# A change to a kernel

A Trainium2 kernel in raw Bass. Each change is traced through the code before it is run; then its result is given, and at the end why.

## The inputs

From the reference program:

~~~python
D_MODEL = 1024
BATCH = 1
SEQ = 2048
DEPTH = 1
DEC_BATCH = 8
DEC_SEQ = 8
PAST_LEN = 4096
PAGE_SIZE = 128
N_MIXERS = 4
W_GRP = D_MODEL // N_MIXERS
D_IN = 9 * W_GRP
LRU_HEADS = 4
LRU_HD = W_GRP // LRU_HEADS
LRU_CONV = 4
LRU_C = 8.0
SCONV_W = 3
S5_CH = 16
S5_GROUPS = W_GRP // S5_CH
S5_STATE = 64
ATT_HEADS = 4
HEAD_DIM = W_GRP // ATT_HEADS
PATTERNS = ((128, 1), (512, 4), (2048, 16))
MAX_WINDOW = 2048
Q_BLK = 128
REL_BUCKETS = 32
REL_MAX_DIST = 2048
N_GROUPS = 4
EXP_PER_GROUP = 8
N_EXPERTS = N_GROUPS * EXP_PER_GROUP
TOP_K = 2
D_EXPERT = 512
MOE_BLK = 128
EPS = 1e-6
NEG = -1e30
kernel_name = 'hybrid_parallel_groups_decode_step'
~~~

The reference program's inputs, by name, type and shape:

~~~text
x_prompt: float32 [1, 2048, 1024]
x_sample: float32 [8, 8, 1024]
c_prompt: float32 [1, 1024]
c_sample: float32 [8, 1024]
state_lru_h: float32 [1, 8, 256]
state_lru_conv: float32 [1, 8, 3, 256]
state_sconv: float32 [1, 8, 2, 256]
state_s5_re: float32 [1, 8, 16, 64]
state_s5_im: float32 [1, 8, 16, 64]
cache_win_k: float32 [1, 8, 2048, 4, 64]
cache_win_v: float32 [1, 8, 2048, 4, 64]
rel_bias: float32 [32, 4]
mod_w: float32 [1, 1024, 6144]
mod_b: float32 [1, 6144]
norm_mix: float32 [1, 1024]
norm_ffn: float32 [1, 1024]
w_in: float32 [1, 1024, 2304]
lru_conv_w: float32 [1, 4, 256]
lru_conv_b: float32 [1, 256]
lru_wa: float32 [1, 4, 64, 64]
lru_ba: float32 [1, 256]
lru_wx: float32 [1, 4, 64, 64]
lru_bx: float32 [1, 256]
lru_lambda: float32 [1, 256]
sconv_w: float32 [1, 3, 256]
s5_log_dt: float32 [1, 16]
s5_a_re: float32 [1, 16, 64]
s5_a_im: float32 [1, 16, 64]
s5_b_re: float32 [1, 16, 64, 16]
s5_b_im: float32 [1, 16, 64, 16]
s5_c_re: float32 [1, 16, 16, 64]
s5_c_im: float32 [1, 16, 16, 64]
s5_d: float32 [1, 256]
s5_glu_w: float32 [1, 256, 512]
s5_glu_b: float32 [1, 512]
q_norm: float32 [1, 64]
k_norm: float32 [1, 64]
out_norm: float32 [1, 1024]
w_out: float32 [1, 1024, 1024]
router_g_w: float32 [1, 1024, 4]
router_g_b: float32 [1, 4]
router_e_w: float32 [1, 1024, 32]
router_e_b: float32 [1, 32]
moe_w_gate: float32 [1, 32, 1024, 512]
moe_w_up: float32 [1, 32, 1024, 512]
moe_w_down: float32 [1, 32, 512, 1024]
~~~

## The kernel

This version passes the check below. Parts that the changes do not touch are left out, as marked.

~~~python
from contextlib import ExitStack
import numpy as np
import concourse.bass as bass
from concourse import mybir
F32 = mybir.dt.float32
I32 = mybir.dt.int32
ALU = mybir.AluOpType
ACT = mybir.ActivationFunctionType
AX = mybir.AxisListType
P = 128
D = 1024
KT = D // P
TP = 2048
NB, NS = 8, 8
# ... lines 15 to 58 left out
SECOND = ["att_exp", "att_max", "att_o", "att_pT", "att_ptA", "att_ptV", "att_pv", "att_s", "dest_ready", "g_mm",
# ... lines 60 to 72 left out
def build(nc, A, O):
    with ExitStack() as ctx:
        sems = {}
        def S(name):
            name = AGAIN.get(name, name)
            if name not in sems:
                sems[name] = ctx.enter_context(nc.semaphore(name))
            return sems[name]
        def linker(eng, name):
            count = [0]
            def link(ins):
                count[0] += 1
                ins.then_inc(S(name), 1)
                eng.wait_ge(S(name), count[0])
            return link
        arena = ctx.enter_context(nc.sbuf_tensor("arena", [P, 53200], F32))
        top = [0]
        def take(n, at=None):
            if at is None:
                at = top[0]
                top[0] += n
            assert at + n <= 53200, (at, n)
            return arena[:, at:at + n]
        bank = [ctx.enter_context(nc.psum_tensor(f"bank{i}", [P, 512], F32)) for i in range(8)]
        ident = take(P)
        ones = take(P)
        jmat = take(P)
        vec = take(NV)
        modT = take(16 * 9).rearrange("p (k b) -> p k b", b=9)
        sc1 = take(8 * 9).rearrange("p (k b) -> p k b", b=9)
        sm = take(400)
# ... lines 104 to 109 stand in the diff
        s5_at = top[0]
        s5p = take(16 * 16).rearrange("p (n g) -> p n g", n=16)
        s5b = take(4 * 256).rearrange("p (n g c) -> p n g c", n=4, g=16)
        pwr = take(9 * 16).rearrange("p (d g) -> p d g", g=16)
        pwi = take(9 * 16).rearrange("p (d g) -> p d g", g=16)
        rot = take(2 * 9 * 16).rearrange("p (r d g) -> p r d g", r=2, g=16)
        ff_at = top[0]
        ff = take(GH * 9 * 16).rearrange("p (g d c) -> p g d c", g=GH, d=9)
        toep = take(GH * P).rearrange("p (g m) -> p g m", g=GH)
        emat_at = top[0]
        emat = take(GH * P).rearrange("p (g m) -> p g m", g=GH)
        emat2 = take(GH * P).rearrange("p (g m) -> p g m", g=GH)
        hfin_at = top[0]
        hfin = take(272)
        hfin_p = hfin[:, 0:16]
        hfin_s = hfin[:, 16:144].rearrange("p (g b) -> p g b", g=16)
        h_at = top[0]
        hT = take(KT * T).rearrange("p (k t) -> p k t", k=KT)
        w_at = top[0]
        wz = take(3 * 1024).rearrange("p (n k m) -> p n k m", n=3, k=KT)
        zst = take(2 * T).rearrange("p (n t) -> p n t", n=2)
        m_at = top[0]
        BW = 2144
        buf = [take(BW) for _ in range(9)]
        m_end = top[0]
        wqkv = take(6144, w_at).rearrange("p (k n) -> p k n", k=KT)
        gain = take(512, w_at + 6144)
        qks = take(3 * 512, emat_at).rearrange("p (n c) -> p n c", n=3)
        v_at = top[0]
        vst = take(2 * 256).rearrange("p (n c) -> p n c", n=2)
        ksq = [take(512, w_at + 6656), take(512, emat_at + 3 * 512)]
        tst = take(512).rearrange("p (n c) -> p n c", n=4)
        kss = take(24).rearrange("p (n h) -> p n h", n=3)
        t1 = take(1024, s5_at).rearrange("p (h k) -> p h k", h=4)
        t2 = take(2048, s5_at + 1024).rearrange("p (h k) -> p h k", h=4)
        tabc = take(3088, s5_at)
        tabs = tabc
        rbx = take(4, s5_at + 3088)
        top[0] = s5_at + 3072
        grow = take(3072).rearrange("p (n d) -> p n d", n=3)
        ts = take(2056, s5_at + 3072)
        mw = take(48).rearrange("p (n h) -> p n h", n=12)
        hsel = take(4)
        so = take(64)
        sst = take(4)
        assert top[0] <= h_at
# ... lines 156 to 162 stand in the diff
        sss = take(1288, kc_at + 5120)
        qb = take(512, kc_at + 6408).rearrange("p (b n m) -> p b n m", b=NB, n=2)
        vc_at = top[0]
        xt = take(2 * 1024).rearrange("p (n d) -> p n d", n=2)
        x1 = take(2 * 1024).rearrange("p (n d) -> p n d", n=2)
        h2 = take(2 * 1024).rearrange("p (n d) -> p n d", n=2)
        h2T = take(2 * 1024).rearrange("p (n k t) -> p n k t", n=2, k=KT)
        vc = take(2 * 2560, vc_at).rearrange("p (n k c) -> p n k c", n=2, k=10)
        vn = take(512, vc_at + 5120).rearrange("p (b c) -> p b c", b=2)
        spp = take(1288, vc_at + 5632)
        sov = take(256, vc_at + 6920)
        spt = take(11 * P).rearrange("p (n m) -> p n m", n=11)
        rw = take(288).rearrange("p (k n) -> p k n", k=KT)
        rb = take(36)
        lgT = take(P)
        fold = take(36)
        osq = take(256)
        nrow = take(1024)
        assert top[0] <= m_at
        top[0] = m_at
# ... lines 183 to 193 left out
        assert top[0] <= 53200
# ... lines 195 to 197 left out
        top[0] = rt_at
# ... lines 199 to 207 left out
        payf = take(NT * 8, top[0] - NT * 8).rearrange("p (i k w) -> p i k w", i=NT, k=2)
# ... lines 209 to 214 left out
        assert top[0] <= kc_at
# ... lines 216 to 223 left out
        top[0] = s5_at
# ... lines 225 to 234 left out
        cur_at = top[0]
# ... lines 236 to 238 left out
        assert top[0] <= h_at
# ... lines 240 to 262 left out
        sk2_d = dram("sk2_d", (4, P, L2))
        sk3_d = dram("sk3_d", (4, NS, L3))
        att_d = dram("att_d", (2, TP, 264))
        smp_d = dram("smp_d", (NB, 4, NS, 64))
        h2_d = dram("h2_d", (T, D))
        tok_d = dram("tok_d", (P * NBLK, 4), I32)
        tok_v = tok_d.rearrange("(p b) w -> p b w", p=P)
        def zc(i, *cs):
            return [("z", i, c) for c in (cs or range(5))]
        def tile(i):
            return ([("qkv", i)] if i < NT else []) + ([("qkn", i - 1)] if 1 <= i <= NT else []) + ([("qkt", i - 2)] if i >= 2 else [])
        SCHEDULE = [("mod",), ("norm1",), *(("z", i, c) for c in range(3) for i in range(2)), ("modp", 0),
                    *(("z", i, c) for c in range(3, 5) for i in range(2)), ("s5par",), *zc(2), ("modp", 1), ("s5tab", 0), *zc(3),
                    ("s5prep", 0), *zc(4, 0, 1), ("s5a", 0, 0), *zc(4, 2), ("s5a", 0, 1), *zc(4, 3), ("s5a", 0, 2),
                    *zc(4, 4), *zc(5, 0), ("s5a", 0, 3), *zc(5, 1, 2), ("s5b", 0), *zc(5, 3, 4), *zc(6, 0), ("s5c", 0), ("s5tab", 1),
                    *zc(6, 1, 2, 3, 4), *zc(7, 0), ("s5prep", 1), *zc(7, 1, 2, 3), ("s5a", 1, 0), *zc(7, 4), *zc(8, 0), ("s5a", 1, 1),
                    *zc(8, 1), ("s5a", 1, 2), *zc(8, 2), ("s5a", 1, 3), *zc(8, 3, 4), ("s5b", 1), *zc(9, 0, 1, 2), ("s5c", 1),
                    *zc(9, 3, 4), *zc(10, 0, 1, 2), ("gluy",), *zc(10, 3, 4), ("tabl",), ("glu", 0), *zc(11, 0, 1), ("wq",), *zc(11, 2, 3, 4), ("glu", 1),
                    ("gluo",), ("sqC",), *tile(0), *tile(1), ("tab",), ("outC",), ("Ac", 0), *tile(2), ("outCn",), ("A", 0), ("Aw", 0), ("Ac", 1),
# ... lines 282 to 288 stand in the diff
                k0 = max(n - 1, 0)
                BLOCKS.append((0, c, n, k0, range(k0, n + 1)))
            for r in range(4):
                BLOCKS.append((1, c, r, c, range(4 * r, 4 * r + c + 1)))
        NU = 4 * len(BLOCKS)
        def unit(u):
            pair = [("au", u), ("au", u + 1)] if u % 2 == 0 else []
# ... lines 296 to 302 stand in the diff
            if hf < 2:
                for f, first in (("sS", 5), ("sV", 18)):
                    for p in range(2):
                        if 0 <= n - first - 6 * p < 3:
                            out.append((f, 2 * hf + p, n - first - 6 * p))
                if n == 13:
                    out += [("sB", hf), ("sE", hf)]
                if 15 <= n < 18:
                    out.append(("sT", hf, n - 15))
            return out
        def tiles(i, j):
            out = [[("pe", i - 1, 1), ("x", i - 1), ("m1", i + 1)],
                   [("m2", i + 1), ("l", i - 2), ("mx", i + 1), ("xt", i)],
                   [("m3", i + 1)],
                   [("n3", i - 1), ("l2", i - 2)],
                   [("pe", i, 0), ("ma", i + 2), ("st", i - 1)],
                   [("mo", i + 1)],
                   [("t", i - 1, 0)],
                   [("t", i - 1, 1)]][j]
# ... lines 322 to 396 left out
        def keys(rr, n, block):
# ... lines 398 to 402 left out
        def att_rows(block):
            ps, c, b, k, vt = BLOCKS[block]
            if ps:
                return att_d[1, 4 * QB * c:4 * QB * (c + 1)].rearrange("(m r) x -> r m x", r=4)[b]
            return att_d[0, QB * b:QB * b + QB]
# ... lines 408 to 422 left out
        def _(sp):
# ... lines 424 to 500 left out
            def bar(step, n):
# ... lines 502 to 509 left out
            def tabl(step):
                sp.wait_ge(S("s5_y"), 2)
                sp.wait_ge(S("s5_fin"), 2)
                sp.dma_start(tabc[0:33], A["tabc"]).then_inc(S("ld_tab"), 16)
                sp.dma_start(rbx[0:33], A["rbx"]).then_inc(S("ld_tab"), 16)
            def tab(step, n):
                if n == 0:
                    sp.wait_ge(S("tab_done"), 1)
                    sp.dma_start(tab_d, tabs[64:68]).then_inc(S("st_tab"), 16)
                if n == 1:
                    sp.wait_ge(S("st_tab"), 16)
                    for h in range(4):
                        row = tab_d[h:h + 1]
                        sp.dma_start(sk1_d[h], row[:, 0:L1].broadcast_to([P, L1])).then_inc(S("st_skew"), 16)
                        sp.dma_start(sk2_d[h], row[:, L1:L1 + L2].broadcast_to([P, L2])).then_inc(S("st_skew"), 16)
                        sp.dma_start(sk3_d[h], row[:, L1 + L2:].broadcast_to([8, L3])).then_inc(S("st_skew"), 16)
                if n == 2:
                    sp.wait_ge(S("st_skew"), 16 * 12)
                    for h in range(4):
# ... lines 529 to 534 stand in the diff
                        sp.dma_start(t1raw[:, h, :], bass.AP(tensor=sk1_d.tensor, offset=h * P * L1 + 127, ap=[[L1 - 1, P], [1, 256]])).then_inc(S("ld_t1"), 16)
                sp.wait_ge(S("st_qkT"), 32 * min(4 * c + 4, NT - 1) + 16 * (c == 4))
                sp.dma_start(qkT[:, 0:2, t0:t0 + w], qkT_d[0:2, :, t0:t0 + w].rearrange("n p t -> p n t")).then_inc(S(f"ld_q{c}"), 16)
                if c == 4:
                    sp.dma_start(kT_s, qkT_d[2:4, :, t0:t0 + w].rearrange("n p t -> p n t")).then_inc(S(f"ld_q{c}"), 16)
                if c < 4:
                    for q in range(2):
                        sp.wait_ge(S(f"st_v{q}"), 16 * (2 * c + 2))
                    v = O["v"][t0:t0 + w]
                    sp.dma_start(kT[:, 0:2 * TP].rearrange("p (c m) -> p c m", c=8)[:, :, QB * c:QB * c + QB],
                                 kT_d[:, :, QB * c:QB * c + QB]).then_inc(S(f"ld_q{c}"), 16)
                    for r in range(4):
                        sp.dma_start(v1[BK * r:BK * r + BK, 4 * c:4 * c + 4], v.rearrange("(b m r) c -> r m b c", m=BK, r=4)[r]).then_inc(S(f"ld_q{c}"), 16)
                    sp.dma_start(v2.rearrange("p (r n) c -> p r n c", n=4)[:, :, c], v.rearrange("(p r) c -> p r c", r=4)).then_inc(S(f"ld_q{c}"), 16)
            def att_out(step, u):
# ... lines 550 to 556 stand in the diff
            def row_att(step, i):
                t0 = i * P
# ... lines 559 to 566 stand in the diff
                    sp.wait_ge(S("st_smp"), 32)
                    for b in range(NB):
                        sp.dma_start(od[8 * b:8 * b + 8, i % 2].rearrange("p (h c) -> p h c", h=4),
                                     smp_d[b].rearrange("h s c -> s h c")).then_inc(S("ld_od"), 16)
            def row_in(step, i):
                r, t0 = rows(i), i * P
                if i >= 2:
                    sp.wait_ge(S("prj_mm"), 2 * (i - 1))
                sp.dma_start(mixl[:, i % 2, :, 0:r], mix_d[:, :, t0:t0 + r].rearrange("k p t -> p k t")).then_inc(S(f"ld_mix{i % 2}"), 16)
            def row_x(step, i):
                r, t0 = rows(i), i * P
                if i < 2:
                    sp.wait_ge(S("smp_o"), 2)
                else:
                    sp.wait_ge(S("x1_ready"), i - 1)
                sp.dma_start(xt[0:r, i % 2], A["x"][t0:t0 + r]).then_inc(S(f"ld_xt{i % 2}"), 16)
            def sample_rows(out, c, done):
                rows_of = mod_d[1:9, c * D:(c + 1) * D]
                sp.dma_start(out, rows_of.unsqueeze(1).broadcast_to([NB, NS, D])).then_inc(S(done), 16)
# ... lines 586 to 633 left out
            run({"mod": mod, "modp": modp, "z": z, "wq": wq, "qkv": qkv, "qkt": qkt, "tabl": tabl, "tabs": tab, "ldq": ldq, "bar": bar,
# ... lines 635 to 637 left out
        def _(pool):
# ... lines 639 to 726 left out
                pool.wait_ge(S("st_y5"), 16 * 2 * CL)
                for j in range(2):
                    pool.dma_start(buf[j][:, 0:T], y5_d[j]).then_inc(S("ld_glu"), 16)
            def out(step):
                row = {"outAn": 0, "outBn": 2, "outCn": 4}[step[0]]
                pool.wait_ge(S("out_normed"), OUTN[step[0][:-1]])
                for j in range(2):
                    pool.dma_start(mix_d[row + j], buf[OUTS[step[0][3]][j]][:, 0:T]).then_inc(S("st_mixd"), 16)
            def bar(step, n):
                if n == 1:
                    pool.wait_ge(S("st_mix"), 16 * 16)
                    pool.wait_ge(S("st_mixd"), 16 * 6)
                barrier(pool)(step, n)
            def smp(step):
                def keys(b):
                    if b >= 2:
                        pool.wait_ge(S("smp_s"), b - 1)
                    pool.dma_start(kc[:, b % 2], A["kc"][b]).then_inc(S(f"ld_kc{b % 2}"), 16)
# ... lines 745 to 750 stand in the diff
                    for b in range(4):
                        for h in range(4):
                            p0 = 32 * b + 8 * h
                            pool.dma_start(ts[p0:p0 + 8, :], bass.AP(tensor=sk3_d.tensor, offset=h * 8 * L3 + 7,
                                                                     ap=[[L3 - 1, 8], [1, 2056]])).then_inc(S("ld_ts"), 16)
                    pool.dma_start(hsel, A["hsel"]).then_inc(S("ld_ts"), 16)
# ... lines 757 to 763 stand in the diff
                pool.dma_start(rb[0:1], A["rb"]).then_inc(S("ld_wo"), 16)
                link(pool.memset(lgT, 0.0))
                link(pool.memset(lgT[96:P], 1.0))
                link(pool.tensor_copy(fold[0:HB], ident[0:HB, 0:36]))
                link(pool.tensor_copy(fold[HB:P], ident[HB:P, HB:HB + 36]))
                pool.sem_inc(S("fold_ready"), 1)
                pool.wait_ge(S("fold_ready"), 1)
                pool.dma_start(fold[HB + 36:HB + 37], A["rb"]).then_inc(S("ld_wo"), 16)
                pool.dma_start(nrow, A["nffn"].broadcast_to([P, D])).then_inc(S("ld_rows"), 16)
                values(6)
                values(7)
                pool.wait_ge(S("smp_exp"), 2)
                pool.dma_start(wo, A["w_out"]).then_inc(S("ld_wo"), 16)
                for q, c in enumerate((2, 4, 3)):
                    pool.dma_start(grow[:, q], mod_d[0:1, c * D:(c + 1) * D].broadcast_to([P, D])).then_inc(S("ld_rows"), 16)
            def rinit(step):
                pool.wait_ge(S("att_pT"), NU)
                pool.wait_ge(S("att_pv"), NU)
# ... lines 782 to 859 left out
            run({"gluo": gluo, "Ac": conv, "Aw": decay, "As": scan, "B": sconv, "outA": outA, "s5prep": s5prep, "s5c": s5_out, "gluy": gluy, "outAn": out, "outBn": out, "outCn": out,
                 "bar": bar, "smp": smp, "rinit": rinit, "sc": scatter, "moe": moe})
        @block.scalar
        def _(act):
# ... lines 864 to 868 left out
            def s5par(step):
                act.wait_ge(S("ld_s5"), 32)
                link(act.activation(s5p[:, 3], s5p[:, 2], ACT.Exp))
                act.sem_inc(S("s5_step"), 1)
                act.wait_ge(S("s5_ang"), 1)
                link(act.activation(s5p[:, 6], s5p[:, 4], ACT.Exp))
                link(act.activation(s5p[:, 13], s5p[:, 4], ACT.Exp, scale=float(CL)))
                link(act.activation(sm[:, 4:6], sm[:, 2:4], ACT.Exp))
# ... lines 877 to 879 left out
            def norm1(step):
# ... lines 881 to 888 left out
                def rstd(*cs):
                    for c in cs:
                        t0, w = CHUNKS[c]
                        act.wait_ge(S("norm1_mm"), c + 1)
                        link(act.activation(rst1[:, t0:t0 + w], bank[SUMB[c]][:, 0:w], ACT.Ln, bias=eps_c, scale=1.0 / D))
                    t = slice(CHUNKS[cs[0]][0], CHUNKS[cs[-1]][0] + CHUNKS[cs[-1]][1])
                    link(act.activation(rst1[:, t], rst1[:, t], ACT.Exp, scale=-0.5))
                    act.sem_inc(S("norm1_rstd"), len(cs))
                def affine(c):
# ... lines 898 to 900 left out
                    for k in range(AFK):
                        link(act.activation(hT[:, k, t0:t0 + w], hT[:, k, t0:t0 + w], ACT.Identity,
                                            bias=modT[:, k, 0:1], scale=1.0))
# ... lines 904 to 943 left out
            def lru(step, j):
# ... lines 945 to 947 left out
                for q, (dst, b) in enumerate(((buf[3], "ba"), (buf[0], "bx"))):
                    for c, (t0, w) in enumerate(CHUNKS):
                        n = base[step] + 5 * q + c
                        act.wait_ge(S("mx_full"), n + 1)
                        link(act.activation(dst[:, t0:t0 + w], mx(n)[:, 0:w], ACT.Sigmoid, bias=V(b, j)))
                        act.sem_inc(S(f"mx_free{n % RB}"), 1)
            def decay(step, j):
                act.wait_ge(S("mixer_done"), done_before("Aw", j))
                link(act.activation(buf[2][:, 0:T], buf[3][:, 0:T], ACT.Exp, scale=sm[:, 14 + j:15 + j]))
                link(act.activation(buf[3][:, 0:T], buf[3][:, 0:T], ACT.Tanh, scale=sm[:, 8 + j:9 + j]))
                link(act.activation(buf[1][:, 0:T], buf[3][:, 0:T], ACT.Sqrt, scale=-1.0))
# ... lines 959 to 975 left out
            def glu(step, h):
                for m in (2 * h, 2 * h + 1):
                    for c, (t0, w) in enumerate(CHUNKS):
                        n = base[step] + 5 * (m % 2) + c
                        act.wait_ge(S("mx_full"), n + 1)
                        link(act.activation(buf[m][:, t0:t0 + w], mx(n)[:, 0:w],
                                            ACT.Identity if m < 2 else ACT.Sigmoid, bias=V("glu_b", m)))
# ... lines 983 to 991 left out
            def out(step):
                act.wait_ge(S("mixer_done"), done_before(step[0]))
                for c, (t0, w) in enumerate(CHUNKS):
                    n = base[step] + c
                    act.wait_ge(S("mx_full"), n + 1)
                    link(act.activation(buf[2][:, t0:t0 + w], mx(n)[:, 0:w], ACT.Ln, bias=eps_c, scale=1.0 / W))
                    act.sem_inc(S(f"mx_free{n % RB}"), 1)
                link(act.activation(buf[2][:, 0:T], buf[2][:, 0:T], ACT.Exp, scale=-0.5))
# ... lines 1000 to 1012 left out
            def qkn(step, i):
                r = rows(i)
                act.wait_ge(S("qk_ss"), i + 1)
                link(act.activation(kss[0:r, i % 3], kss[0:r, i % 3], ACT.Ln, bias=eps_c[0:r], scale=1.0 / 64))
                link(act.activation(kss[0:r, i % 3], kss[0:r, i % 3], ACT.Exp, scale=-0.5))
                act.sem_inc(S("qk_sqrt"), 1)
            def bias_order(step):
# ... lines 1020 to 1022 left out
                act.sem_inc(S("t1_ready"), 1)
# ... lines 1024 to 1032 left out
                                  mx(n)[:, 256:512].rearrange("p (n m r) -> p n r m", n=2, r=4)))
                else:
                    link(act.copy(tst[:, :, 0:r], mx(n).rearrange("p (n t) -> p n t", n=4)[:, :, 0:r]))
                act.sem_inc(S(f"mx_free{n % RB}"), 1)
                act.sem_inc(S("qkT_ready"), 1)
            def bar(step, n):
                if n == 1:
                    for q in range(2):
                        act.wait_ge(S(f"st_v{q}"), 16 * (9 - q))
                barrier(act)(step, n)
                act.preload_act_table_set("natural_log_exp_and_others")
            def tab(step):
                for c in range(7):
                    w = min(512, L1 + L2 + L3 - 512 * c)
                    n = base[step] + c
                    act.wait_ge(S("mx_full"), n + 1)
                    link(act.copy(tabs[64:68, 512 * c:512 * c + w], mx(n)[0:4, 0:w]))
                    act.sem_inc(S(f"mx_free{n % RB}"), 1)
                act.sem_inc(S("tab_done"), 1)
# ... lines 1052 to 1059 stand in the diff
                    w = 128 * len(BLOCKS[u // 4][4])
                    act.wait_ge(S("att_pT"), u + 1)
                    if u >= 4:
                        act.wait_ge(S("att_pv"), u - 3)
                    link(act.copy(pt[:, u % 4, 0:w], bank[2 + u % 2][:, 0:w]))
                    act.sem_inc(S("att_ptA"), 1)
            def smp_exp(step, hf):
                act.wait_ge(S("smp_max"), hf + 1)
                link(act.activation(spp, sss, ACT.Exp, bias=sst[:, 1:2], accum_out=sst[:, 2:3]))
                act.sem_inc(S("smp_exp"), 1)
            def smp_turned(step, hf, q):
                act.wait_ge(S("smp_pT"), 3 * hf + q + 1)
                w = 4 if q < 2 else 2
                link(act.copy(spt[:, 4 * q:4 * q + w], bank[5 + q][:, 0:P * w].rearrange("p (n m) -> p n m", m=P)))
                if q == 2:
                    link(act.copy(spt[0:8, 10], bank[7][0:8, 2 * P:3 * P]))
                act.sem_inc(S("smp_pt"), 1)
            def mrg_exp(step, i):
                if i < NT - 1:
                    act.wait_ge(S("mrg_d"), i + 1)
                    link(act.activation(mw[:, 4:6], mw[:, 2:4], ACT.Exp))
                    act.sem_inc(S("mrg_e"), 1)
            def mrg_rstd(step, i):
                r = rows(i)
                act.wait_ge(S("mrg_ss"), i + 1)
                link(act.activation(mw[0:r, 9, 0:1], mw[0:r, 9, 0:1], ACT.Ln, bias=eps_c[0:r], scale=1.0 / W))
                link(act.activation(mw[0:r, 9, 0:1], mw[0:r, 9, 0:1], ACT.Exp, scale=-0.5))
                act.sem_inc(S("mrg_rstd"), 1)
            def mrg_turned(step, i):
# ... lines 1089 to 1092 left out
                for k in range(2):
                    link(act.activation(odt[:, i % 2, k, 0:r], bank[7][:, k * P:k * P + r], ACT.Copy, scale=V("out_norm", 6 + k)))
# ... lines 1095 to 1102 left out
            def x1_squares(step, i):
# ... lines 1104 to 1108 left out
                link(act.activation(h2[0:r, i % 2], x1[0:r, i % 2], ACT.Square, accum_out=mw[0:r, 10, 0:1]))
                link(act.activation(mw[0:r, 10, 0:1], mw[0:r, 10, 0:1], ACT.Ln, bias=eps_c[0:r], scale=1.0 / D))
                link(act.activation(mw[0:r, 11, 0:1], mw[0:r, 10, 0:1], ACT.Exp, scale=-0.5))
# ... lines 1112 to 1133 left out
            def gate_exp(step, b):
                n = len(batch(b))
                act.wait_ge(S("rt_oh"), b + 1)
                link(act.activation(gx[:, 0:n], gx[:, 0:n], ACT.Exp))
                link(act.activation(dif[:, 0:n], dif[:, 0:n], ACT.Exp))
# ... lines 1139 to 1148 left out
            def moe(step):
# ... lines 1150 to 1175 left out
                def scale(n, s):
# ... lines 1177 to 1179 left out
                    act.activation(fac, g2p, ACT.Identity, bias=curf[:, s, 1:2], scale=curf[:, s, 0:1]).then_inc(S("fac_ready"), 1)
                def body(it):
                    last = isinstance(it, int) and it == LAST
                    for s in range(2):
# ... lines 1184 to 1188 left out
                        scale(n, s)
# ... lines 1190 to 1195 left out
            run({"mod": mod, "s5par": s5par, "norm1": norm1, "z": z, "A": lru, "Aw": decay, "s5c": s5_out, "gluy": gluy,
                 "glu": glu, "sqA": out_sq, "sqB": out_sq, "sqC": out_sq, "outA": out, "outB": out, "outC": out, "qkv": qkv, "qkn": qkn,
                 "t1p": bias_order, "qkt": qkt, "bar": bar, "tab": tab, "au": att_exp, "at": att_turned, "sE": smp_exp, "sT": smp_turned,
# ... lines 1199 to 1201 left out
        def _(dve):
# ... lines 1203 to 1360 left out
                dve.sem_inc(S("hs_ready"), 1)
# ... lines 1362 to 1545 left out
                link(dve.tensor_reduce(s, ksq[i % 2][0:r].rearrange("p (h e) -> p h e", e=64), AX.X, ALU.add))
                dve.sem_inc(S("qk_ss"), 1)
            def qkn(step, i):
                r = rows(i)
                s = kss[0:r, i % 3]
                dve.wait_ge(S("qk_sqrt"), i + 1)
                if i >= 3:
                    dve.wait_ge(S(f"st_k{i % 3}"), 16 * (i // 3))
                    dve.wait_ge(S("qkT_ready"), i - 2)
                q = qks[0:r, i % 3]
                link(TT(q.rearrange("p (h e) -> p h e", e=64), bank[i % 3][0:r].rearrange("p (h e) -> p h e", e=64),
                        bc(s, 64), ALU.mult))
                link(TT(q, q, gain[0:r], ALU.mult))
                dve.sem_inc(S("qk_ready"), 1)
            def att_max(step, u):
                ps = BLOCKS[u // 4][0]
                w = 128 * len(BLOCKS[u // 4][4])
                tab = (t2 if ps else t1)[:, u % 4]
# ... lines 1564 to 1575 stand in the diff
            def att_turned(step, u):
                if u % 2 == 0:
                    w = 128 * len(BLOCKS[u // 4][4])
                    dve.wait_ge(S("att_pT"), u + 1)
                    if u >= 4:
                        dve.wait_ge(S("att_pv"), u - 3)
                    link(dve.tensor_copy(pt[:, u % 4, 0:w], bank[2 + u % 2][:, 0:w]))
                    dve.sem_inc(S("att_ptV"), 1)
            def att_out(step, u):
# ... lines 1585 to 1591 stand in the diff
                link(dve.memset(qb, 0.0))
                for hp in range(2):
                    for hx in range(2):
                        rr = slice(64 * hx, 64 * hx + 64)
                        link(dve.tensor_copy(qb[rr, :, hp, 8 * (2 * hp + hx):8 * (2 * hp + hx) + 8],
                                             qkT[rr, hp, TP:T].rearrange("p (b s) -> p b s", b=NB)))
                dve.sem_inc(S("qb_ready"), 1)
            def smp_max(step, hf):
                dve.wait_ge(S("ld_ts"), 16 * 17)
                tb = ts[:, 0:2048].rearrange("p (m r) -> p r m", r=16)
                dve.wait_ge(S("smp_s"), 4 * hf + 4)
                if hf:
                    dve.wait_ge(S("smp_exp"), 1)
                for q in range(2):
                    link(TT(sss[:, 512 * q:512 * q + 512].rearrange("p (r m) -> p r m", r=4),
                            bank[5 + q][:, :].rearrange("p (r m) -> p r m", r=4), tb[:, 4 * q:4 * q + 4, :], ALU.add))
                link(TT(sss[:, 1024:1280].rearrange("p (r m) -> p r m", r=8),
                        bank[7][:, 0:256].rearrange("p (r m) -> p r m", r=8), tb[:, 8:16, 96:128], ALU.add))
                link(TT(sss[:, 1280:1288], bank[7][:, 256:264], ts[:, 2048:2056], ALU.add))
# ... lines 1611 to 1639 left out
            def mrg_sum(step, i):
# ... lines 1641 to 1661 left out
                link(dve.tensor_tensor_reduce(out=osq[0:r], in0=o, in1=o, scale=1.0, scalar=0.0, op0=ALU.mult, op1=ALU.add, accum_out=ss))
# ... lines 1663 to 1858 left out
            run({"modp": modp, "s5par": s5par, "norm1": norm1, "Ac": conv, "Ap": lru, "As": scan, "B": sconv, "s5tab": s5tab,
                 "s5prep": s5prep, "s5a": s5_in, "s5b": s5_turn, "gluy": gluy, "gluo": gluo, "outAn": out, "outBn": out, "outCn": out,
                 "qkv": qkv, "qkn": qkn, "bar": barrier(dve),
                 "au": att_max, "at": att_turned, "ao": att_out, "qb": sample_queries, "sB": smp_max, "so": smp_out, "growv": grows,
# ... lines 1863 to 1865 left out
        def _(pe):
            mm = pe.matmul
            def mod_mm(p):
                for h in range(2):
                    pe.wait_ge(S(f"ld_modw{2 * p + h}"), 16)
                for k in range(KT):
                    for h in range(2):
                        ins = mm(bank[7 - 2 * p][64 * h:64 * h + 9, :], cS[:, k, :], modw[:, 2 * p + h, k, :], start=(k == 0), stop=(k == KT - 1),
# ... lines 1874 to 1880 left out
            def modp(step, p):
# ... lines 1882 to 1885 left out
                for k in range(KT):
                    for h in range(4):
                        ins = mm(bank[7][32 * h:32 * h + 9, :], cS[:, k, :], modw[:, h, k, :], start=(k == 0), stop=(k == KT - 1),
                                 tile_position=(0, 32 * h))
                ins.then_inc(S("modp_mm"), 1)
            def sums(c):
# ... lines 1892 to 1895 left out
                mm(bank[SUMB[c]][:, 0:w], ones, ssum[:, c % 2, 0:w], start=True, stop=True).then_inc(S("norm1_mm"), 1)
# ... lines 1897 to 1906 left out
            def z(step, i, c):
# ... lines 1908 to 1919 left out
                for k in range(KT):
                    ins = mm(bank[n % 2][:, 0:w], wz[:, i % 3, k, :], hT[:, k, t0:t0 + w], start=(k == 0), stop=(k == KT - 1))
# ... lines 1922 to 1926 left out
            def lru(step, j):
                pe.wait_ge(S("lru_y"), j + 1)
                pe.wait_ge(S("ld_gatew"), 16)
                for q in range(2):
                    for c, (t0, w) in enumerate(CHUNKS):
                        n = base[step] + 5 * q + c
                        mx_take(pe, n)
                        mm(mx(n)[:, 0:w], gatew[:, 2 * q + j, :], buf[4 * (j + 1)][:, t0:t0 + w], start=True, stop=True).then_inc(S("mx_full"), 1)
            def s5prep(step, j):
# ... lines 1936 to 1938 left out
                for q in range(GH):
                    if q % 4 == 0:
                        mx_take(pe, b0 + q // 4)
                    ins = mm(mx(b0 + q // 4)[0:16, (q % 4) * P:(q % 4 + 1) * P], s5b[:, 0, GH * j + q, :],
# ... lines 1943 to 1953 left out
            def s5_in(step, j, h):
# ... lines 1955 to 1958 left out
                for m in range(2):
                    for q, e in enumerate((emat, emat2)):
                        n = base[step] + 2 * m + q
                        mx_take(pe, n)
                        mm(mx(n)[:, 0:NC], e[:, 2 * h + m, :], ub[:, 2 * h + m, :], start=True, stop=True).then_inc(S("mx_full"), 1)
            def s5_turn(step, j):
# ... lines 1965 to 1967 left out
                for q in range(4):
                    n = base[step] + q
                    mx_take(pe, n)
                    mm(mx(n), jmat, gg[:, 2 * q:2 * q + 2, :], start=True, stop=True).then_inc(S("mx_full"), 1)
                n = base[step] + 4
                mx_take(pe, n)
                mm(mx(n)[:, 0:64], jmat, hb[:, :, NCP:NC], start=True, stop=True).then_inc(S("mx_full"), 1)
            def s5_out(step, j):
# ... lines 1976 to 1979 left out
                for g in range(GH):
                    n = base[step] + g
                    mx_take(pe, n)
                    mm(mx(n)[:, 0:NC], toep[:, g, :], ub[:, g, :], start=True, stop=False)
                    mm(mx(n)[:, 0:NC], ff[:, g, 1:CL + 1, :], hb[:, g, :], start=False, stop=True).then_inc(S("mx_full"), 1)
            def glu(step, h):
# ... lines 1986 to 1989 left out
                for m in (2 * h, 2 * h + 1):
                    for c, (t0, w) in enumerate(CHUNKS):
                        n = base[step] + 5 * (m % 2) + c
                        mx_take(pe, n)
                        for k in range(2):
                            ins = mm(mx(n)[:, 0:w], gw[:, k, m * P:(m + 1) * P], buf[4 + k][:, t0:t0 + w], start=(k == 0), stop=(k == 1))
                        ins.then_inc(S("mx_full"), 1)
            def out(step):
                pe.wait_ge(S("out_sq"), OUTN[step[0]])
                for c, (t0, w) in enumerate(CHUNKS):
                    n = base[step] + c
                    mx_take(pe, n)
                    for j in range(2):
                        ins = mm(mx(n)[:, 0:w], ones, buf[SQRS[step[0][3]][j]][:, t0:t0 + w], start=(j == 0), stop=(j == 1))
                    ins.then_inc(S("mx_full"), 1)
            def qkv(step, i):
# ... lines 2006 to 2011 left out
                if i == NT - 1:
                    pe.wait_ge(S("v_free"), i)
                    for k in range(KT):
                        mm(bank[i % 3][LOW], hT[:, k, t0:t0 + r], wqkv[:, k, 0:512], start=(k == 0), stop=(k == KT - 1), tile_position=(0, 0))
                        ins = mm(bank[7][HIGH, 0:256], hT[:, k, t0:t0 + r], wqkv[:, k, 512:768], start=(k == 0), stop=(k == KT - 1),
# ... lines 2017 to 2019 left out
                for k in range(KT):
                    mm(bank[i % 3][0:r], hT[:, k, t0:t0 + r], wqkv[:, k, 0:512], start=(k == 0), stop=(k == KT - 1))
                if i >= 1:
                    pe.wait_ge(S("v_free"), i)
                for k in range(KT):
                    ins = mm(bank[7][0:r, 0:256], hT[:, k, t0:t0 + r], wqkv[:, k, 512:768], start=(k == 0), stop=(k == KT - 1))
# ... lines 2026 to 2034 left out
            def tab(step):
                pe.wait_ge(S("ld_tab"), 32)
                for c in range(7):
# ... lines 2038 to 2040 left out
                    mm(mx(n)[0:4, 0:w], rbx[0:33], tabc[0:33, 512 * c:512 * c + w], start=True, stop=True).then_inc(S("mx_full"), 1)
            def att_scores(step, u):
                ps, c, b, k, vt = BLOCKS[u // 4]
                h = u % 4
                rr = slice(64 * (h % 2), 64 * (h % 2) + 64)
                if u % 32 == 0:
                    pe.wait_ge(S(f"ld_q{c}"), 16 * 7)
                if u >= 2:
                    pe.wait_ge(S("att_max"), u - 1)
                mm(bank[u % 2][:, 0:128 * len(vt)], queries(rr, h // 2, u // 4), keys(rr, h // 2, u // 4), start=True, stop=True).then_inc(S("att_s"), 1)
            def att_turn(step, u):
                vt = BLOCKS[u // 4][4]
                pe.wait_ge(S("att_exp"), u + 1)
                if u >= 2:
                    pe.wait_ge(S("att_ptA" if u % 2 else "att_ptV"), u // 2)
                for c in range(len(vt)):
                    ins = pe.transpose(bank[2 + u % 2][:, c * P:(c + 1) * P], ssb[:, u % 4, c * P:(c + 1) * P], ident)
                ins.then_inc(S("att_pT"), 1)
            def att_pv(step, u):
                ps, n, q, k, vt = BLOCKS[u // 4]
# ... lines 2061 to 2070 stand in the diff
                hf, p = divmod(pair, 2)
                two = [(b, slice(32 * (b % 4), 32 * (b % 4) + 32)) for b in (2 * pair, 2 * pair + 1)]
                if c == 0:
                    for b, rr in two:
                        pe.wait_ge(S(f"ld_kc{b % 2}"), 16 * (b // 2 + 1))
                    pe.wait_ge(S("qb_ready"), 1)
                if hf and p == 0:
                    pe.wait_ge(S("smp_pt"), 3)
                    if c == 2:
                        pe.wait_ge(S("smp_o"), 1)
                c0, w = ((0, 512), (512, 512), (1024, 256))[c]
                for hp in range(2):
                    for b, rr in two:
                        mm(bank[5 + c][rr, 0:w], qb[:, b, hp, :], kc[:, b % 2, hp, c0:c0 + w], start=(hp == 0), stop=(hp == 1),
                           tile_position=(0, rr.start))
                if c == 2:
                    for hp in range(2):
                        for b, rr in two:
                            ins = mm(bank[7][rr, 256:264], qb[:, b, hp, :], kT_s[:, hp, 8 * b:8 * b + 8],
# ... lines 2090 to 2099 left out
            def smp_pv(step, pair, part):
# ... lines 2101 to 2106 left out
                for c in range(*VPART[part]):
                    for b, rr in two:
                        if c < 10:
                            mm(bank[7][rr, 0:256], spt[:, c, rr], vc[:, b % 2, c, :], start=(c == 0), stop=False, tile_position=(0, rr.start))
                        else:
                            mm(bank[7][rr, 0:256], spt[0:8, 10, rr], vn[0:8, b % 2], start=False, stop=True,
# ... lines 2113 to 2123 left out
            def own_prj(i, part):
# ... lines 2125 to 2129 left out
                for k in (2 * part, 2 * part + 1):
                    l = mixl[:, i % 2, k, LOW] if k < 6 else odt[:, i % 2, k - 6, LOW]
                    one = mm(bank[5][LOW], l, wo[:, k, 0:512], start=(k == 0), stop=(k == KT - 1), tile_position=(0, 0))
                    two = mm(bank[6][HIGH], l, wo[:, k, 512:1024], start=(k == 0), stop=(k == KT - 1), tile_position=(0, HB))
# ... lines 2134 to 2136 left out
            def prj(step, i, q, part):
# ... lines 2138 to 2151 left out
                for k in (2 * part, 2 * part + 1):
                    l = mixl[:, i % 2, k, 0:r] if k < 6 else odt[:, i % 2, k - 6, 0:r]
                    ins = mm(bank[5 + q][0:r], l, wo[:, k, 512 * q:512 * q + 512], start=(k == 0), stop=(k == KT - 1))
# ... lines 2155 to 2164 left out
            def logits(step, i):
# ... lines 2166 to 2168 left out
                if i < NT - 1:
                    for k in range(4):
                        for q in range(2):
                            ins = mm(bank[7][HB * q:HB * q + 36, 0:P], rw[:, 4 * q + k, :], h2T[:, i % 2, 4 * q + k, :],
# ... lines 2173 to 2175 left out
                for k in range(KT):
                    mm(bank[7][0:r, 0:36], h2T[:, i % 2, k, 0:r], rw[:, k, :], start=(k == 0), stop=False)
                mm(bank[7][0:r, 0:36], ones[0:1, 0:r], rb[0:1, :], start=False, stop=True).then_inc(S("b7_full"), 1)
            def logits_out(step, i):
                pe.wait_ge(S("b7_free"), B7[step])
                mm(bank[7][:, 0:36], lgT[0:HB + 37], fold[0:HB + 37], start=True, stop=True).then_inc(S("b7_full"), 1)
            def ranks(step, b):
# ... lines 2183 to 2187 left out
                mm(bank[7][:, 0:32 * n], tri, mf, start=True, stop=True)
                mm(bank[7][:, P:P + 32 * n], ones, mf, start=True, stop=True).then_inc(S("b7_full"), 1)
# ... lines 2190 to 2193 left out
            def moe(step):
# ... lines 2195 to 2222 left out
                def up(n, s, w, full):
# ... lines 2224 to 2230 left out
                    if full:
                        for bk, m, name in ((2, wg, "g_mm"), (3, wu, "u_mm")):
                            for k in range(KT):
                                ins = mm(bank[bk][:, :], xgT[:, s, k, :], m[w][:, k, :], start=(k == 0), stop=(k == KT - 1))
                            ins.then_inc(S(name), 1)
                        return
                    for k in range(KT):
                        gate = mm(bank[2][HIGH, :], xgT[:, s, k, LOW], wg[w][:, k, :], start=(k == 0), stop=(k == KT - 1), tile_position=(0, HB))
                        rise = mm(bank[3][LOW, :], xgT[:, s, k, LOW], wu[w][:, k, :], start=(k == 0), stop=(k == KT - 1), tile_position=(0, 0))
# ... lines 2240 to 2249 left out
                def down(n, s, w, full):
# ... lines 2251 to 2256 left out
                    if full:
                        for h in range(2):
                            for k in range(4):
                                ins = mm(bank[4 + h][:, :], hhT[:, k, :], wd[w][:, k, 512 * h:512 * h + 512], start=(k == 0), stop=(k == 3))
                    else:
                        for k in range(4):
                            mm(bank[4][LOW, :], hhT[:, k, LOW], wd[w][:, k, 0:512], start=(k == 0), stop=(k == 3), tile_position=(0, 0))
                            ins = mm(bank[5][HIGH, :], hhT[:, k, LOW], wd[w][:, k, 512:1024], start=(k == 0), stop=(k == 3), tile_position=(0, HB))
# ... lines 2265 to 2279 left out
            run({"modp": modp, "norm1": norm1, "z": z, "A": lru, "s5prep": s5prep, "s5a": s5_in, "s5b": s5_turn, "s5c": s5_out,
                 "glu": glu, "outA": out, "outB": out, "outC": out, "qkv": qkv, "qkt": qkt, "bar": barrier(pe),
# ... lines 2282 to 2386 left out
~~~

## The check

Each version is built for the chip and then run in the instruction-level simulator with its race detector on. The run must end, and the outputs must be finite and agree with the reference within bounds. A version can fail by a data race, a semaphore race, a deadlock, NaN or inf, wrong values, a read of memory that it has not written, or a refusal by the build. The simulator fills memory that was never written with NaN and refuses most reads of bytes that still belong to an earlier tile.

## Change 1, to the kernel above

~~~diff
--- before.py
+++ after.py
@@ -104,6 +104,7 @@
         def V(name, i=None):
             a, w = VCOLS[name]
             return vec[:, a:a + w] if i is None else vec[:, a + i:a + i + 1]
+        gatew_at = top[0]
         gatew = take(4 * P).rearrange("p (n m) -> p n m", n=4)
         lg = take(NT * 36).rearrange("p (i n) -> p i n", i=NT)
         zero = lg.rearrange("p i n -> p (i n)")[:, 0:512]
@@ -156,7 +157,8 @@
         top[0] = h_at
         ssb = take(2048).rearrange("p (n k) -> p n k", n=4)
         pt = take(2048).rearrange("p (n k) -> p n k", n=4)
-        ost = take(2 * 264).rearrange("p (n h c) -> p n h c", n=2, h=4)
+        ost = [take(264), take(264), take(264, gatew_at)]
+        ost = [o.rearrange("p (h c) -> p h c", h=4) for o in ost]
         kc_at = top[0]
         wo = take(8192).rearrange("p (k n) -> p k n", k=KT)
         kc = take(2 * 2560, kc_at).rearrange("p (n h k) -> p n h k", n=2, h=2)
@@ -282,7 +284,7 @@
                     *tile(3), ("tabs", 0), ("Ap", 0), ("As", 0), *tile(4), *tile(5), ("A", 1), ("Aw", 1), *tile(6), ("tabs", 1), ("Ap", 1), ("As", 1), *tile(7),
                     ("sqA",), ("B", 0), *tile(8), ("outA",), ("outAn",), *tile(9), ("tabs", 2), ("B", 1), *tile(10), ("sqB",), *tile(11), ("outB",),
                     ("outBn",), *tile(12), *tile(13), ("ldq", 0), *tile(14), ("ldq", 1), ("t1p",), *tile(15), ("ldq", 2), *tile(16), *tile(17), *tile(18),
-                    ("bar", 1), ("ldq", 4), ("ldq", 3), ("smp",)]
+                    ("bar", 1), ("ldq", 4), ("smp",)]
         BLOCKS = []
         for c in range(4):
             for n in range(4 * c, 4 * c + 4):
@@ -296,7 +298,7 @@
             return [(f, n) for f, n in [("ao", u - 3), *pair, ("at", u - 1), ("ap", u - 2)] if 0 <= n < NU]
         VPART = ((0, 4), (4, 8), (8, 11))
         def sample(u):
-            out = [("qb",)] if u == 4 else []
+            out = [("qb",)] if u == 4 else [("ldq", 3)] if u == 28 else []
             if u in (28, 56):
                 out.append(("so", u // 28 - 1))
             hf, n = divmod(u, 28)
@@ -529,6 +531,8 @@
                         sp.dma_start(t2[:, h, :], bass.AP(tensor=sk2_d.tensor, offset=h * P * L2 + 127, ap=[[L2 - 1, P], [1, 512]])).then_inc(S("ld_t1"), 16)
             def ldq(step, c):
                 t0, w = CHUNKS[c]
+                if c == 3:
+                    sp.wait_ge(S("t1_ready"), 1)
                 if c == 0:
                     sp.wait_ge(S("st_mixd"), 16 * 6)
                     for h in range(4):
@@ -550,7 +554,7 @@
                 if u % 4 == 3:
                     bk = u // 4
                     sp.wait_ge(S("att_o"), bk + 1)
-                    sp.dma_start(att_rows(bk), ost[:, bk % 2].rearrange("p h c -> p (h c)")).then_inc(S(f"st_att{bk % 2}"), 16)
+                    sp.dma_start(att_rows(bk), ost[bk % 3].rearrange("p h c -> p (h c)")).then_inc(S(f"st_att{bk % 3}"), 16)
             def smp_out(step, hf):
                 sp.wait_ge(S("smp_o"), hf + 1)
                 sp.dma_start(smp_d[4 * hf:4 * hf + 4].rearrange("b h s c -> (b h s) c"), so).then_inc(S("st_smp"), 16)
@@ -559,8 +563,8 @@
                 if i >= 2:
                     sp.wait_ge(S("mrg_o"), i - 1)
                 if i < NT - 1:
-                    for q in range(2):
-                        sp.wait_ge(S(f"st_att{q}"), 64 * (i // 4 + 1))
+                    for q in range(3):
+                        sp.wait_ge(S(f"st_att{q}"), 16 * len(range(q, 8 * (i // 4 + 1), 3)))
                     sp.dma_start(ma[:, i % 2].rearrange("p q h c -> p q (h c)"),
                                  att_d[:, t0:t0 + P].rearrange("q t c -> t q c")).then_inc(S(f"ld_ma{i % 2}"), 16)
                 else:
@@ -745,6 +749,8 @@
                 def values(b):
                     if b >= 2:
                         pool.wait_ge(S("smp_pv"), b - 1)
+                    else:
+                        pool.wait_ge(S("att_o"), 2 + b)
                     pool.dma_start(vc[:, b % 2], A["vc"][b]).then_inc(S(f"ld_vc{b % 2}"), 16)
                     pool.dma_start(vn[0:8, b % 2], O["v"][TP + 8 * b:TP + 8 * b + 8]).then_inc(S(f"ld_vc{b % 2}"), 16)
                 def tables():
@@ -757,7 +763,7 @@
                 keys(0)
                 keys(1)
                 tables()
-                for f, b in ((values, 0), (values, 1), (keys, 2), (keys, 3), (keys, 4), (keys, 5), (values, 2), (values, 3),
+                for f, b in ((keys, 2), (keys, 3), (values, 0), (values, 1), (keys, 4), (keys, 5), (values, 2), (values, 3),
                              (values, 4), (values, 5), (keys, 6), (keys, 7)):
                     f(b)
                 pool.dma_start(rw, A["rw"]).then_inc(S("ld_wo"), 16)
@@ -1052,8 +1058,8 @@
             def att_exp(step, u):
                 w = 128 * len(BLOCKS[u // 4][4])
                 act.wait_ge(S("att_max"), u + 1)
-                link(act.activation(ssb[:, u % 4, 0:w], ssb[:, u % 4, 0:w], ACT.Exp, bias=ost[:, (u // 4) % 2, u % 4, 64:65], scale=-1.0,
-                                    accum_out=ost[:, (u // 4) % 2, u % 4, 65:66]))
+                link(act.activation(ssb[:, u % 4, 0:w], ssb[:, u % 4, 0:w], ACT.Exp, bias=ost[(u // 4) % 3][:, u % 4, 64:65], scale=-1.0,
+                                    accum_out=ost[(u // 4) % 3][:, u % 4, 65:66]))
                 act.sem_inc(S("att_exp"), 1)
             def att_turned(step, u):
                 if u % 2:
@@ -1564,12 +1570,12 @@
                 if u == 0:
                     dve.wait_ge(S("ld_t1"), 16 * 8)
                     dve.wait_ge(S("t1_ready"), 1)
-                if u % 4 == 0 and u >= 8:
-                    dve.wait_ge(S(f"st_att{(u // 4) % 2}"), 16 * (u // 8))
+                if u % 4 == 0 and u >= 12:
+                    dve.wait_ge(S(f"st_att{(u // 4) % 3}"), 16 * (u // 12))
                 if u >= 4:
                     dve.wait_ge(S("att_pT"), u - 3)
                 dve.wait_ge(S("att_s"), u + 1)
-                m = ost[:, (u // 4) % 2, u % 4, 64:65]
+                m = ost[(u // 4) % 3][:, u % 4, 64:65]
                 link(dve.tensor_tensor_reduce(out=ssb[:, u % 4, 0:w], in0=bank[u % 2][:, 0:w], in1=tab[:, tab.shape[1] - w:],
                                               scale=-1.0, scalar=3e38, op0=ALU.add, op1=ALU.min, accum_out=m))
                 dve.sem_inc(S("att_max"), 1)
@@ -1585,7 +1591,7 @@
                 if u % 4 == 3:
                     bk = u // 4
                     dve.wait_ge(S("att_pv"), u + 1)
-                    link(dve.tensor_copy(ost[:, bk % 2, :, 0:64], bank[4][:, 0:256].rearrange("p (h c) -> p h c", h=4)))
+                    link(dve.tensor_copy(ost[bk % 3][:, :, 0:64], bank[4][:, 256 * (bk % 2):256 * (bk % 2) + 256].rearrange("p (h c) -> p h c", h=4)))
                     dve.sem_inc(S("att_o"), 1)
             def sample_queries(step):
                 dve.wait_ge(S("ld_q4"), 32)
@@ -2061,10 +2067,10 @@
                 h, bk = u % 4, u // 4
                 v = v2 if ps else v1
                 pe.wait_ge(S("att_ptA" if u % 2 else "att_ptV"), u // 2 + 1)
-                if h == 0 and bk:
-                    pe.wait_ge(S("att_o"), bk)
+                if h == 0 and bk >= 2:
+                    pe.wait_ge(S("att_o"), bk - 1)
                 for c, t in enumerate(vt):
-                    ins = mm(bank[4][:, 64 * h:64 * h + 64], pt[:, u % 4, c * P:(c + 1) * P], v[:, t, 64 * h:64 * h + 64],
+                    ins = mm(bank[4][:, 256 * (bk % 2) + 64 * h:256 * (bk % 2) + 64 * h + 64], pt[:, u % 4, c * P:(c + 1) * P], v[:, t, 64 * h:64 * h + 64],
                              start=(c == 0), stop=(c == len(vt) - 1))
                 ins.then_inc(S("att_pv"), 1)
             def smp_scores(step, pair, c):
~~~

### Trace

1. Hunks in order.
- H1: `gatew_at` records the SBUF offset of `gatew` (512 floats).
- H2: `ost` becomes three slots of 264 floats; slot 2 lies over `gatew`.
- H3, H4: `("ldq", 3)` leaves the schedule tail and enters `sample(u)` at u == 28.
- H5: `ldq(3)` on SP waits `t1_ready` >= 1.
- H6: SP `att_out` stores `ost[bk % 3]`, semaphore `st_att{bk % 3}`; `st_att2` is new.
- H7: `row_att` waits on three `st_att` semaphores.
- H8, H9: Pool `values(0)`, `values(1)` wait `att_o` >= 2, 3; `keys(2)`, `keys(3)` move ahead of them.
- H10, H11: ACT `att_exp` and DVE `att_max` use `ost[(u // 4) % 3]`; reuse wait is `16 * (u // 12)` from u = 12.
- H12: DVE `att_out` reads `bank[4]` columns `256 * (bk % 2)` to +256.
- H13: PE `att_pv` writes the same half and waits `att_o` >= bk - 1 for bk >= 2, in place of `att_o` >= bk for bk >= 1.

2. Sizes. `BLOCKS` has 4 x (4 + 4) = 32 entries, NU = 128. `top[0]` advances 264 + 264 = 528 floats, equal to the former `take(2 * 264)`, since `take(n, at)` with an address does not move `top`. `kc_at` is unchanged. Slot 2 takes 264 of the 512 floats of `gatew` and stops short of `lg`.

3. Is `gatew` dead when slot 2 is first written? Its printed reader is PE `lru`: `mm(mx(n)[:, 0:w], gatew[:, 2 * q + j, :], ...)` at `("A", 0)` and `("A", 1)`, both before `("bar", 1)`. The first write of slot 2 is `accum_out=m` in `att_max` at u = 8, after `dve.wait_ge(S("att_s"), 9)`. The Trainium skill, TensorE: Matmul & The Clock Gate, states that matmuls start and end in program order, so that increment follows the `lru` matmuls. Columns 64, 65 and 0:64 of each head are written by `att_max`, `att_exp` and `att_out` before the store, 66 x 4 = 264 floats, so the store reads nothing stale.

4. `st_att` counts. Slot 0 holds bk = 0, 3, ..., 30; slot 1 bk = 1, ..., 31; slot 2 bk = 2, ..., 29.
- u = 12 (bk 3, slot 0): waits 16, the store of bk 0.
- u = 20 (bk 5, slot 2): `20 // 12` = 1, waits 16, the store of bk 2.
- u = 124 (bk 31, slot 1): waits 160; earlier stores are bk 1, 4, ..., 28, ten of them.
Each store to a slot depends on `att_o` >= bk + 1, which DVE raises only after its reuse wait, so one DMA per semaphore is in flight. `row_att` with i = 0..3 needs blocks 0..7: q = 0 gives 0, 3, 6 (48), q = 1 gives 1, 4, 7 (48), q = 2 gives 2, 5 (32). With i = 12..15: 176, 176, 160, the totals 11, 11 and 10 stores. The counts match. How a new semaphore name is handled through `AGAIN` and `SECOND` is in lines left out.

5. `bank[4]`, first trips. `unit(u)` yields `ao` u-3, the `au` pair, `at` u-1, `ap` u-2.
- PE order: unit 5 has `at 4`, `ap 3`; unit 6 has `au 6`, `au 7`, `at 5`, `ap 4`.
- DVE order: unit 4 has `au 4`, `au 5`; unit 5 has `at 4`; unit 6 has `ao 3`, `au 6`, `au 7`.
`ao 3` (bk 0) waits `att_pv` >= 4, then copies `bank[4][:, 0:256]` on all 128 partitions and raises `att_o` to 1. `ap 4` (bk 1, h 0) writes `bank[4][:, 256:320]` on all 128 partitions.

6. Is `ap 4` ordered against the copy in `ao 3`? The removed line `if h == 0 and bk: pe.wait_ge(S("att_o"), bk)` made it wait for `att_o` >= 1. The new test `bk >= 2` is false for bk = 1. The PE waits between `ap 3` and `ap 4`, beside those of `sS` in `sample(5)` (`ld_kc0`, `ld_kc1` and `qb_ready`, which DVE raises at u = 4, before `ao 3`):
- `au 6`: `att_max` >= 5, `au 7`: `att_max` >= 6, raised by DVE `au 4`, `au 5` in unit 4, before `ao 3`.
- `at 5`: `att_exp` >= 6, which rests on `att_max` >= 6; `att_ptA` >= 2, raised by ACT `at 3`.
- `ap 4`: `att_ptV` >= `4 // 2 + 1` = 3, raised by DVE `at 4` in unit 5, before `ao 3`.
None of these comes from a DVE instruction after the copy. In the other direction, the copy waits only for `att_pv` >= 4, which `ap 3` raises. The PE write of columns 256:320 and the DVE read of columns 0:256 have no order between them.

7. Middle and last trips. bk 2 (`ap 8`) waits `att_o` >= 1 and writes columns 0:64; the copy of bk 0 from those bytes is done, so same-byte reuse is ordered. The copy of bk 1 (`ao 7`, columns 256:512, raises `att_o` to 2) stands in unit 10 with `ap 8`, and the waits of `ap 8` (`att_ptV` >= 5, `att_max` >= 10) come from units 9 and 8. bk 31 (`ap 124`) waits `att_o` >= 30 while the copy of bk 30 raises it to 31. The overlap of step 6 recurs for all 31 block boundaries.

8. Do disjoint columns make this legal? `bank[4]` is `[P, 512]` fp32, one 2 KiB bank; both halves share it, on all four quadrants. The Trainium skill, PSUM — Partial Sum Buffer, states that two engines on one bank and quadrant at once raise a collision error even at disjoint columns, and that raw code has to guard by bank and quadrant, not by address. The unordered pair of step 6 is a PE write and a DVE read of that kind: a bank conflict.

9. Written-bits. `start=(c == 0)` in `ap 4` clears the bits of the whole bank but not the data, and each head's group ends before the next starts, so values in the other half stay readable. No wrong sum arises from the flags.

10. `ldq 3` at u = 28. SP waits `t1_ready` >= 1, raised at `("t1p",)` before the barrier, then `st_qkT` >= 512 and `st_v` >= 128, also earlier work. PE needs `ld_q3` >= 112 at u = 96, seven DMAs, unchanged. `t1_ready` is reached long before, so SP does not stall there.

11. Pool order. `keys(2)`, `keys(3)` wait `smp_s` >= 1, 2 from `sS` at n = 5..7, which needs no values. `values(0)`, `values(1)` wait `att_o` >= 2, 3, raised at units 10 and 14; `sV` starts at n = 18. `keys(4)` waits `smp_s` >= 3 from n = 11..13, which needs `keys(2)`, `keys(3)`, now issued earlier. No cycle appears in the printed lines.

12. Weighing. Semaphore counts, the `gatew` overlay and the Pool order close on printed lines. The one open finding is the PE write of `ap 4` into `bank[4]` against the DVE copy of `ao 3`, unordered on every schedule and first met at bk = 1. The remaining doubt is whether the detector judges PSUM by bank or only by bytes, since the bytes are disjoint. The forecast is a PSUM bank conflict reported as a data race.

Verdict before the run: it fails with a data race (chance of passing: 17 in 100).

### Result

The version failed with a data race.

~~~text
PsumBankConflict: PSUM bank conflict (core 0): PE WRITE(bank4) and the earlier DVE READ(bank4) both use PSUM bank 4, partitions 0-31, and nothing orders them: the earlier instruction is DVE instruction #749 and engine PE is only synchronized with DVE instructions through #748.
Prior Instruction I-7282 : DVE TensorCopy wait:S[ld_modw0]>=4 out=[dt.float32@arena_set+12729:[[53200, 128], [66, 4], [1, 64]]] in=[dt.float32@bank4_set:[[512, 128], [1, 256]]]  update:S[dve_own]++1
Current Instruction I-11802 :  PE Matmult wait:S[hs_ready]>=3 out=[dt.float32@bank4_set+256:[[512, 128], [1, 64]]] in=[dt.float32@arena_set+41273:[[53200, 128], [1, 64]], dt.float32@arena_set+10681:[[53200, 128], [1, 128]]] start_tensor_calc=True stop_tensor_calc=False tile_size=(128, 128) tile_position=(0, 0) 
~~~

## Trying a fix

Steps 6 and 8 found this. PE I-11802 writes `bank4_set+256`, the first product of bk 1; DVE I-7282, instruction #749, is the bk 0 copy, and PE is synchronized only through #748. Restoring the `att_o` wait covers every block boundary.

~~~diff
--- before.py
+++ after.py
@@ -2068,6 +2068,6 @@
                 v = v2 if ps else v1
                 pe.wait_ge(S("att_ptA" if u % 2 else "att_ptV"), u // 2 + 1)
-                if h == 0 and bk >= 2:
-                    pe.wait_ge(S("att_o"), bk - 1)
+                if h == 0 and bk:
+                    pe.wait_ge(S("att_o"), bk)
                 for c, t in enumerate(vt):
                     ins = mm(bank[4][:, 256 * (bk % 2) + 64 * h:256 * (bk % 2) + 64 * h + 64], pt[:, u % 4, c * P:(c + 1) * P], v[:, t, 64 * h:64 * h + 64],
~~~

Waiting for `att_o` >= bk puts each new block's first write after the previous copy, and that copy already waits for all earlier writes through `att_pv`. In unit 6 DVE runs `ao 3` before `au 6`, so no wait cycle arises. The halves and three `ost` slots stay. The risk is a second fault that the early stop hid, in the `gatew` overlay, the moved `ldq` 3 or the Pool order; the counts there close, so passing is likely. Chance of passing: 79 in 100.

The patched version passed the check.

The run confirms that the restored wait clears the bank conflict and that `ldq` 3, the `gatew` overlay and the Pool order pass together; none of them was tested alone, and the patched version was not run on a chip. The patch cures the fault. It gives up the overlap of one block's copy with the next block's products, so the two column halves stay but serve no purpose. No other printed place needs mending.

## Why change 1 failed

The deciding rule comes from the Trainium skill, PSUM — Partial Sum Buffer: two engines may not access one bank and quadrant at once, even at disjoint columns. Before the change, `if h == 0 and bk:` with `pe.wait_ge(S("att_o"), bk)` kept PE out of `bank[4]` until DVE had finished its linked copy of the block before.

On a chip (not run), that page gives `PSUM_COLLISION`, status 1004, and mostly wrong data for the colliding reader whenever the two overlap in time.

The trace in hindsight. Steps 6 and 8 hold and decided the case. The doubt of step 12 is settled: the detector judges PSUM by bank, not only by bytes. Step 4 left `AGAIN` and `SECOND` to left-out lines, and step 3 rested on the printed reader of `gatew` only; the patched version keeps the three-slot `ost`, the overlay, `st_att2` and the Pool order, so the check accepts them together in the simulator. The recurrence at later blocks in step 7 was not run, since the check stopped at bk = 1.

To carry over. When a raw Bass change double-buffers PSUM by column halves and loosens the wait between the PE writer and the DVE reader, check whether both halves lie in one 2 KiB bank and quadrant. If they do, the write of each block must still be ordered against the read of the block before it, including the first trip, which the new condition skips.
